# A change to a kernel

A Trainium2 kernel in Tile for eight cores. Each change is traced through the code before it is run; then its result is given, and at the end why.

## The inputs

From the reference program:

~~~python
D_MODEL = 2048
BATCH = 1
SEQ = 512
DEPTH = 1
CHUNK = 64
Q_BLOCK = 128
EPS = 1e-6
ROPE_THETA = 10000.0
M_HEADS = 4
M_DV = D_MODEL // 2 // M_HEADS
M_DQK = M_DV // 2
M_CONV = 4
GATE_CAP = 15.0
M_WIDTH = M_HEADS * M_DV
A_HEADS = 8
A_DH = D_MODEL // 2 // A_HEADS // 2
A_DV = 2 * A_DH
A_WIDTH = A_HEADS * A_DV
D_FF = -(-8 * D_MODEL // (3 * 256)) * 256
N_MQK = M_HEADS * M_DQK
IN_SIZES = (N_MQK, N_MQK, M_WIDTH, M_WIDTH, M_HEADS, M_HEADS,
            2 * A_HEADS * A_DH, 2 * A_HEADS * A_DH, A_WIDTH)
N_IN = sum(IN_SIZES)
kernel_name = "hybrid_mlstm_diffattn_block"
_drawn_inputs = setup_float32
def setup_float32(seed: int = 0) -> dict:
    key = jax.random.key(0)
    ks = jax.random.split(key, 20)
    f32 = jnp.float32
    def nrm(k, shape, s):
        return s * jax.random.normal(k, shape, f32)
    return {
        "x": nrm(ks[0], (BATCH, SEQ, D_MODEL), 1.0),
        "norm1_g": 1.0 + nrm(ks[1], (DEPTH, D_MODEL), 0.02),
        "w_in": nrm(ks[2], (DEPTH, D_MODEL, N_IN), D_MODEL ** -0.5),
        "conv_w": nrm(ks[3], (DEPTH, M_CONV, 2 * N_MQK), M_CONV ** -0.5),
        "conv_b": nrm(ks[4], (DEPTH, 2 * N_MQK), 0.02),
        "b_igate": nrm(ks[5], (DEPTH, M_HEADS), 0.1),
        "b_fgate": jnp.linspace(3.0, 6.0, M_HEADS, dtype=f32)[None, :] + nrm(ks[6], (DEPTH, M_HEADS), 0.1),
        "mnorm_g": 1.0 + nrm(ks[7], (DEPTH, M_HEADS, M_DV), 0.02),
        "lambda_q1": nrm(ks[8], (DEPTH, A_DH), 0.1),
        "lambda_k1": nrm(ks[9], (DEPTH, A_DH), 0.1),
        "lambda_q2": nrm(ks[10], (DEPTH, A_DH), 0.1),
        "lambda_k2": nrm(ks[11], (DEPTH, A_DH), 0.1),
        "subln_g": 1.0 + nrm(ks[12], (DEPTH, A_DV), 0.02),
        "w_out": nrm(ks[13], (DEPTH, M_WIDTH + A_WIDTH, D_MODEL), (M_WIDTH + A_WIDTH) ** -0.5),
        "norm2_g": 1.0 + nrm(ks[14], (DEPTH, D_MODEL), 0.02),
        "w_gate": nrm(ks[15], (DEPTH, D_MODEL, D_FF), D_MODEL ** -0.5),
        "w_up": nrm(ks[16], (DEPTH, D_MODEL, D_FF), D_MODEL ** -0.5),
        "w_down": nrm(ks[17], (DEPTH, D_FF, D_MODEL), D_FF ** -0.5),
        "final_g": 1.0 + nrm(ks[18], (D_MODEL,), 0.02),
    }
def setup_float32(seed=0):
    import zlib
    import numpy as np
    out = dict(_drawn_inputs(seed))
    spreads = {}
    factors = {'conv_b': 8.0,
     'b_igate': 64.0,
     'mnorm_g': 89.601,
     'lambda_k1': 8.0,
     'lambda_q2': 8.0,
     'subln_g': 65.441,
     'norm2_g': 12.471,
     'final_g': 22.878}
    for name, (base, spread) in spreads.items():
        noise = np.random.default_rng([zlib.crc32(name.encode()), seed]).standard_normal(out[name].shape)
        drawn = base * np.exp(spread * noise) if base else spread * noise
        out[name] = __import__('jax').numpy.asarray(drawn.astype(out[name].dtype))
    for name, factor in factors.items():
        out[name] = (out[name] * factor).astype(out[name].dtype)
    return out
def setup_inputs():
    return {k: jnp.asarray(v).astype(jnp.bfloat16) for k, v in setup_float32(0).items()}
~~~

## The kernel

This version passes the check below. Parts that the changes do not touch are left out, as marked.

~~~python
import math
import ml_dtypes
import numpy as np
import concourse.bass as bass
from concourse import mybir
ACT = mybir.ActivationFunctionType
ALU = mybir.AluOpType
BF = mybir.dt.bfloat16
F32 = mybir.dt.float32
AX = mybir.AxisListType
EPS = 1e-6
def input_shard_spec():
    eight = ("core_a", "core_b", "hbm")
    return {
        "w_out": (None, None, eight),
# ... lines 16 to 19 left out
def _const_bf():
    ident = np.eye(128, dtype=np.float32)
    perm = np.zeros((128, 128), np.float32)
# ... lines 23 to 27 left out
    for m in range(128):
        dh = m % 64
        if dh < 32:
            perm[m + 32, m] = -1.0
        else:
            perm[m - 32, m] = 1.0
        cos[m] = np.cos(ang[dh % 32])
        sin[m] = np.sin(ang[dh % 32])
    maskl = np.zeros((128, 128), np.float32)
    maskr = np.zeros((128, 128), np.float32)
    for c in range(2):
        maskl[c * 64, 0:64] = -1e30
        maskr[c * 64, 64:128] = 1.0
    return ident.astype(ml_dtypes.bfloat16), np.concatenate([perm, maskl, maskr, cos, sin], axis=1).astype(ml_dtypes.bfloat16)
def _const_f32():
    s = np.arange(128)[:, None]
    t = np.arange(128)[None, :]
    mask = np.where(s <= t, 0.0, -1e30).astype(np.float32)
    ident = np.eye(128, dtype=np.float32)
    return np.concatenate([ident, mask], axis=1)
def kernel(tc, ins, outs):
    nc = tc.nc
    G = [list(range(8))]
    PE, DVE, SC, POOL, SP = nc.tensor, nc.vector, nc.scalar, nc.gpsimd, nc.sync
    x = ins["x"][0]
    w_in = ins["w_in"][0].rearrange("(a p) n -> p a n", p=128)
    out = outs[0][0]
    c_id, c_rest = _const_bf()
# ... lines 56 to 62 stand in the diff
        cf = keep.tile([128, 256], F32, name="cf_s")
        ident = ident_t[:]
        perm = cbf[:, 0:128]
        maskl = cbf[:, 128:256]
        maskr = cbf[:, 256:384]
        cos = cbf[:, 384:896]
        sin = cbf[:, 896:1408]
        identf = cf[:, 0:128]
        maskc = cf[:, 128:256]
        bufA = keep.tile([128, 12288], BF, tag="A", name="bufA")
        bufB = keep.tile([128, 12288], BF, tag="B", name="bufB")
        xs = bufA[:, 0:8192].rearrange("p (t d) -> p t d", t=4)
        xT = bufB[:, 0:8192].rearrange("p (k t) -> p k t", k=16)
        wo = keep.tile([128, 16, 256], BF, name="wo")
        wg = keep.tile([128, 16, 768], BF, name="wg")
        catm = [keep.tile([128, 8, 256], BF, name=f"catm{h}") for h in range(2)]
        cata = [keep.tile([128, 8, 256], BF, name=f"cata{h}") for h in range(2)]
        xg = keep.tile([128, 2, 8, 2, 256], BF, name="xg")
        ss1g = keep.tile([128, 8, 4], F32, name="ss1g")
        ss2g = keep.tile([128, 2, 8, 2], F32, name="ss2g")
        hssg = keep.tile([128, 2, 8, 2], F32, name="hssg")
        onesf = keep.tile([128, 128], F32, name="onesf")
        onesb = keep.tile([128, 1], BF, name="onesb")
        mhalf = keep.tile([128, 4], F32, name="mhalf")
        gfb = keep.tile([128, 256], BF, name="gfb")
        vec1 = keep.tile([16, 128], BF, name="vec1")
        vec2 = keep.tile([32, 128], BF, name="vec2")
        v1T = keep.tile([128, 16], F32, name="v1T")
        vT = keep.tile([128, 32], F32, name="vT")
        x1b = keep.tile([128, 2, 512], BF, name="x1b")
        rs2bc = keep.tile([128, 512], F32, name="rs2bc")
        rs2h = keep.tile([128, 256], F32, name="rs2h")
        def rstd_from(ss, n, out_t, width, eps=EPS):
            DVE.tensor_scalar(out_t, ss, 1.0 / n, eps, ALU.mult, ALU.add)
            POOL.tensor_tensor(out_t, out_t, mhalf[:, 0:width], ALU.pow)
        def bcast_cols(nat, pool, p, dst):
            diag = pool.tile([128, 4, 128], F32, name="diag")
            for t in range(4):
                DVE.tensor_scalar(diag[:, t, :], identf, nat[:, t:t + 1], None, ALU.mult)
            for t in range(4):
                PE.matmul(p[:, t * 128:(t + 1) * 128], lhsT=onesf[:], rhs=diag[:, t, :], start=True, stop=True)
            SC.copy(dst, p[:])
        wgr = ins["w_gate"][0].rearrange("(k p) n -> p k n", p=128)
        wur = ins["w_up"][0].rearrange("(k p) n -> p k n", p=128)
        def gate_load(dst):
            POOL.memset(dst, 0.0)
        def load_cols(w, wr, lo, n, src):
            gate_load(w[0:1, 0:1, lo:lo + 1])
            SP.dma_start(out=w[:, :, lo:lo + n], in_=wr[:, :, src])
        with (
            tc.sbuf_pool(name="early", bufs=1) as ea,
            tc.psum_pool(name="ps", bufs=1) as ps,
        ):
          qkx_t = ea.tile([128, 8, 512], BF, name="qkx")
          with (
            tc.collective(
                replica_groups=G,
# ... lines 120 to 126 stand in the diff
            def acc(shape=(128, 512), dt=F32):
                return ps.tile(list(shape), dt, tag="acc", bufs=2, name="acc")
            def scp(shape=(128, 512), dt=F32):
                return ps.tile(list(shape), dt, tag="sc", bufs=2, name="sc")
            def tp(shape, dt=BF):
                return ps.tile(list(shape), dt, tag="tp", bufs=2, name="tp")
            def scr():
                return ea.tile([128, 515], F32, tag="scr", bufs=8, name="scr")
            def b1():
                return ea.tile([128, 512], BF, tag="b1", bufs=8, name="b1")
            def bcast(dst, src, sem, pat="R p f -> S p R f"):
                inc = cc.remote_dma_broadcast_einops(dst, src, remote_sem=sem, repeat=pat)
                cc.wait_inc(sem, inc, acquire=[dst])
            wT = [b[:, 8192 + i * 2048:10240 + i * 2048].rearrange("p (k c) -> p k c", k=16) for b in (bufA, bufB) for i in range(2)]
            wN = ea.tile([128, 16, 256], BF, name="wN")
            wG = ea.tile([128, 16, 8], BF, name="wG")
            xo = ea.tile([128, 4, 256], BF, name="xo")
            xoT = ea.tile([128, 2, 2, 256], F32, name="xoT")
            xog = ea.tile([128, 2, 2, 256], F32, name="xog")
            qkx = qkx_t
            xr = x.rearrange("(t p) d -> p t d", p=128)
            def load_x(q, c):
                q.dma_start(out=xs[:, :, c * 512:(c + 1) * 512], in_=xr[:, :, c * 512:(c + 1) * 512])
            DVE.memset(vec2[:], 0.0)
            SC.dma_start(out=vec1[:], in_=ins["norm1_g"][0].rearrange("(a p) -> a p", p=128))
            load_x(SC, 0)
            SC.dma_start(out=ident, in_=cid_d[:, :])
            load_x(SC, 1)
            load_x(SC, 2)
            load_x(SC, 3)
            G2, CW, CB, MG, SG = 0, 2, 6, 7, 8
            gb = ea.tile([1, 2, 4], BF, name="gb")
            lamr = ea.tile([1, 4, 64], BF, name="lamr")
            POOL.dma_start(out=vec2[8:9, :], in_=ins["subln_g"][:, :])
            POOL.dma_start(out=gb[:, 0, :], in_=ins["b_igate"][:, :])
            POOL.dma_start(out=gb[:, 1, :], in_=ins["b_fgate"][:, :])
            for i, n in enumerate(("lambda_q1", "lambda_k1", "lambda_q2", "lambda_k2")):
                POOL.dma_start(out=lamr[:, i, :], in_=ins[n][:, :])
            pid = nc.partition_id()
            head = pid // 2
            odd = pid % 2
            c0 = odd * 512 + head * 128
            SP.dma_start(out=xo[:], in_=xr[:, :, bass.ds(pid * 256, 256)])
            SP.dma_start(out=vec2[2:6, :], in_=ins["conv_w"][0][:, bass.ds(c0, 128)])
            SP.dma_start(out=vec2[6:7, :], in_=ins["conv_b"][:, bass.ds(c0, 128)])
            SP.dma_start(out=vec2[0:2, :], in_=ins["norm2_g"][0, bass.ds(pid * 256, 256)].rearrange("(a p) -> a p", p=128))
            SP.dma_start(out=vec2[7:8, :], in_=ins["mnorm_g"][0].rearrange("h (a p) -> (h a) p", p=128)[bass.ds(pid, 1), :])
            SP.dma_start(out=cf[:], in_=cf_d[:, :])
            DVE.memset(onesf[:], 1.0)
            DVE.memset(onesb[:], 1.0)
            DVE.memset(mhalf[:], -0.5)
            ss1 = ea.tile([128, 4], F32, name="ss1")
            for t in range(4):
                sq = b1()[:, 0:256]
                sl = xo[:, t, :]
                if t % 2:
                    SC.activation(sq[:], sl, ACT.Square, accum_out=ss1[:, t:t + 1])
                else:
                    DVE.scalar_tensor_tensor(sq[:], sl, 1.0, sl, ALU.mult, ALU.mult, accum_out=ss1[:, t:t + 1])
            bcast(ss1g[:], ss1[:], s_ss1)
            gate_load(wT[0][0:1, 0:1, 0:1])
            gate_load(wT[0][0:1, 8:9, 0:1])
            for h in range(2):
                SP.dma_start(out=wT[0][:, h * 8:h * 8 + 8, :], in_=w_in[:, h * 8:h * 8 + 8, bass.ds(c0, 128)])
            SP.dma_start(out=wG[:], in_=w_in[:, :, 3072:3080])
            SP.dma_start(out=wT[1], in_=w_in[:, :, bass.ds(pid * 128 + 4104, 128)])
            SP.dma_start(out=cbf[:], in_=cbf_d[:, :])
# ... lines 194 to 200 stand in the diff
            DVE.tensor_copy(out=v1T[:], in_=vp[:])
            for k in range(16):
                p = (lambda: acc((128, 512), BF), lambda: tp([128, 512]), lambda: scp((128, 512), BF))[k % 3]()
                for t in range(4):
                    PE.transpose(p[:, t * 128:(t + 1) * 128], xs[:, t, k * 128:(k + 1) * 128], ident)
                if k % 2:
                    SC.activation(xT[:, k, :], p[:], ACT.Copy, scale=v1T[:, k:k + 1])
                else:
                    DVE.tensor_scalar(xT[:, k, :], p[:], v1T[:, k:k + 1], None, ALU.mult)
            rs1 = ea.tile([128, 4], F32, name="rs1")
            DVE.tensor_reduce(rs1[:], ss1g[:].rearrange("p r t -> p t r"), AX.X, ALU.add)
            rstd_from(rs1[:], 2048, rs1[:], 4)
            vp = tp([128, 32])
            PE.transpose(vp[:], vec2[:], ident[0:32, 0:32])
            DVE.tensor_copy(out=vT[:], in_=vp[:])
# ... lines 216 to 364 stand in the diff
                    SC.activation(Dt[:, b, b * 128:(b + 1) * 128], nMd[:, b, :], ACT.Exp, bias=an[:, b:b + 1])
# ... lines 366 to 426 stand in the diff
                PE.matmul(pa[:, 4 + t:5 + t], lhsT=mr[:, t * 128:(t + 1) * 128], rhs=onesf[0:1, 0:1], start=True, stop=True)
            PE.matmul(pa[:, 8:9], lhsT=onesf[0:1, :], rhs=l1[:], start=True, stop=True)
            an = ea.tile([128, 4], F32, name="an")
# ... lines 430 to 480 stand in the diff
                for c, src in ((8, cata[h]), (0, catm[h])):
                    for m in range(2):
                        for k in range(8):
                            PE.matmul(po[:, m, :], lhsT=wo[:, c + k, m * 128:(m + 1) * 128], rhs=src[:, k, :], start=(c == 8 and m == 0 and k == 0), stop=(c == 0 and m == 1 and k == 7), skip_group_check=True)
                x1g = b1()[:].rearrange("p (m t) -> p m t", m=2)
                for m in range(2):
                    DVE.scalar_tensor_tensor(x1g[:, m, :], po[:, m, :], vT[:, G2 + m:G2 + m + 1], xog[:, h, m, :], ALU.mult, ALU.add)
                bcast(xg[:, h], x1g, s_x[h], "R p m t -> S p R m t")
                x1 = scr()[:, 0:512].rearrange("p (m t) -> p m t", m=2)
                DVE.tensor_tensor(x1, po[:], xoT[:, h], ALU.add)
                sq = b1()[:].rearrange("p (m t) -> p m t", m=2)
                SC.activation(sq, x1, ACT.Square)
                pss = tp([128, 2], F32)
                for i in range(2):
                    for m in range(2):
                        PE.matmul(pss[:, i:i + 1], lhsT=sq[:, m, i * 128:(i + 1) * 128], rhs=onesb[:], start=(m == 0), stop=(m == 1))
# ... lines 497 to 504 stand in the diff
            tc.sbuf_pool(name="late", bufs=1, reuse_waits="tile") as la,
            tc.psum_pool(name="ps2", bufs=1, reuse_waits="tile") as ps2,
            tc.manual_schedule(),
        ):
            def acc(shape=(128, 512), dt=F32):
                return ps2.tile(list(shape), dt, tag="acc", bufs=8, name="acc")
            def gu(p, w, j, hs):
                rhs_of = xg[:, hs]
                n = 512 if hs == slice(0, 2) else 256
                o = p[:, 0:512] if n == 512 else p[:, hs.start * 256:hs.start * 256 + 256]
                for k in range(16):
                    rhs = rhs_of[:, :, k // 2, k % 2, :]
                    PE.matmul(o.rearrange("p (h t) -> p h t", h=n // 256), lhsT=w[:, k, j * 128:(j + 1) * 128], rhs=rhs, start=(k == 0), stop=(k == 15))
            pgu = [(acc(), acc()) for j in range(2)]
            for h in range(2):
                for j in range(2):
                    gu(pgu[j][0], wg, j, slice(h, h + 1))
                    gu(pgu[j][1], wu, j, slice(h, h + 1))
            rs2 = la.tile([128, 4], F32, name="rs2")
            DVE.tensor_reduce(rs2[:].rearrange("p (h i) -> p h i", h=2), ss2g[:].rearrange("p h r i -> p h i r"), AX.X, ALU.add)
            rstd_from(rs2[:], 2048, rs2[:], 4)
            bcast_cols(rs2, la, acc(), rs2bc[:])
            DVE.tensor_copy(out=rs2h[:], in_=rs2bc[:, bass.ds(odd * 256, 256)])
            actg = [la.tile([128, 8, 512 if j < 5 else 256], BF, name=f"actg{j}") for j in range(6)]
            fing = [la.tile([128, 8, 129], F32, name=f"fing{t}") for t in range(4)]
            wd = keep.tile([128, 12288], BF, tag="B", name="wd")[:, 0:11264].rearrange("p (k c) -> p k c", k=44)
            wdr = ins["w_down"][0].rearrange("(k p) n -> p k n", p=128)
            with tc.collective(replica_groups=G, shared_outs=[a[:] for a in actg + fing], sems=10) as cc:
                sems = cc.sems
                def bcast(dst, src, sem, pat="R p f -> S p R f"):
                    inc = cc.remote_dma_broadcast_einops(dst, src, remote_sem=sem, repeat=pat)
                    cc.wait_inc(sem, inc, acquire=[dst])
                def finish_act(j, pg, pu, n, rbc):
                    g = la.tile([128, n], F32, tag="g", bufs=2, name="g")
                    DVE.tensor_tensor(g[:], pg[:, 0:n], rbc, ALU.mult)
                    s = g
                    SC.activation(s[:], g[:], ACT.Silu)
                    u = la.tile([128, n], F32, tag="uu", bufs=2, name="uu")
                    DVE.tensor_tensor(u[:], pu[:, 0:n], rbc, ALU.mult)
                    a = la.tile([128, n], BF, tag="a", bufs=2, name="a")
                    DVE.tensor_tensor(a[:], s[:], u[:], ALU.mult)
                    bcast(actg[j][:], a[:], sems[j])
                def load_wd(c):
                    k = c * 11
                    gate_load(wd[0:1, k:k + 1, 0:1])
                    SP.dma_start(out=wd[:, k:k + 11, :], in_=wdr[:, k:k + 11, :])
                finish_act(0, *pgu[0], 512, rs2bc[:])
                load_cols(wg, wgr, 640, 128, slice(640, 768))
                load_cols(wu, wur, 640, 128, slice(640, 768))
# ... lines 554 to 556 left out
                for j in range(2, 5):
                    pg, pu = acc(), acc()
                    gu(pg, wg, j, slice(0, 2))
                    gu(pu, wu, j, slice(0, 2))
# ... lines 561 to 564 left out
                pg, pu = acc(), acc()
                for p, w in ((pg, wg), (pu, wu)):
                    for k in range(16):
                        PE.matmul(p[:, 0:256], lhsT=w[:, k, 640:768], rhs=xg[:, bass.ds(odd, 1), k // 2, k % 2, :], start=(k == 0), stop=(k == 15))
                finish_act(5, pg, pu, 256, rs2h[:])
                pd = {}
                def down(t, js, shared):
                    tsl = slice(t * 128, (t + 1) * 128)
                    if t not in pd:
                        pd[t] = acc((128, 256))
                        for m in range(2):
                            PE.matmul(pd[t][:, m * 128:(m + 1) * 128], lhsT=x1b[:, m, tsl], rhs=ident, start=(m == 0), stop=False, skip_group_check=True)
                    p = pd[t]
                    for j in js:
                        for r in range(8):
                            PE.matmul(p[:], lhsT=actg[j][:, r, tsl], rhs=wd[:, (r // 2) * 11 + (r % 2) * 6 + j, :], start=False, stop=False, skip_group_check=True)
                    if shared:
                        for q in range(4):
                            PE.matmul(p[:], lhsT=actg[5][:, 2 * q + t // 2, (t % 2) * 128:(t % 2 + 1) * 128], rhs=wd[:, q * 11 + 5, :], start=False, stop=(q == 3), skip_group_check=True)
                def fin_send(t):
                    p = pd[t]
                    fin = la.tile([128, 129], F32, tag="fin", bufs=2, name="fin")
                    j = la.tile([128, 256], BF, tag="fj", bufs=2, name="fj")
                    SC.activation(j[:], p[:], ACT.Square, accum_out=fin[:, 128:129])
                    DVE.tensor_tensor(fin[:, 0:128].bitcast(BF), p[:], gfb[:], ALU.mult)
                    bcast(fing[t][:], fin[:], sems[6 + t])
# ... lines 591 to 611 left out
~~~

## The check

Each version is built for the chip and then run in the instruction-level simulator with its race detector on. The run must end, and the outputs must be finite and agree with the reference within bounds. A version can fail by a data race, a semaphore race, a deadlock, NaN or inf, wrong values, a read of memory that it has not written, or a refusal by the build. The simulator fills memory that was never written with NaN and refuses most reads of bytes that still belong to an earlier tile. Tile gives a tile its slot at its first write; tiles of one tag take their slots in the order in which the code first writes them, while other ready work may be reordered; a deadlock over slots is found when the kernel is built. The race detector takes semaphore waits and drains, with what follows from them, as order. Queue order serves between TensorE's matmuls and transposes, except in the row-tile case below; on another engine it does not order a compute instruction's write after an earlier compute instruction's read, whatever the distance. It also counts as data races, when nothing orders them, two engines on one PSUM bank and 32-partition quadrant, reads included; two matmuls from different row tiles of one tiling mode into one bank and quadrant; and two Pool instructions in which different Q7 cores both read or both write the same 16 partitions, the cores being counted from each operand's start partition. A wait on an engine's compute instruction covers its earlier compute instructions. Most reads of SBUF or PSUM bytes last written under another tensor's name are refused, padding included.

## Change 1, to the kernel above

~~~diff
--- before.py
+++ after.py
@@ -56,7 +56,6 @@
     cid_d = nc.inline_tensor(c_id, name="cid")
     cbf_d = nc.inline_tensor(c_rest, name="cbf")
     cf_d = nc.inline_tensor(_const_f32(), name="cf32")
-    M_SP, M_POOL = mybir.EngineType.SP, mybir.EngineType.Pool
     with tc.sbuf_pool(name="keep", bufs=1) as keep:
         ident_t = keep.tile([128, 128], BF, name="ident")
         cbf = keep.tile([128, 1408], BF, name="cbf_s")
@@ -120,7 +119,7 @@
                 shared_outs=[ss1g[:], qkx_t[:], hssg[:], xg[:], ss2g[:]] + [c[:] for c in catm + cata],
                 sems=14,
             ) as cc,
-            tc.manual_schedule(engines={M_SP, M_POOL}),
+            tc.manual_schedule(),
         ):
             s_ss1, s_qk, *s_rest = cc.sems
             s_h, s_cm, s_ca, s_x, s_s2 = (s_rest[2 * i:2 * i + 2] for i in range(5))
@@ -194,7 +193,6 @@
             SP.dma_start(out=wT[2], in_=w_in[:, :, bass.ds(pid * 128 + 3080, 128)])
             SP.dma_start(out=wN[:, :, 0:128], in_=w_in[:, :, bass.ds(pid * 128 + 5128, 128)])
             SP.dma_start(out=wN[:, :, 128:256], in_=w_in[:, :, bass.ds(pid * 128 + 1024, 128)])
-            SP.dma_start(out=wT[3], in_=w_in[:, :, bass.ds(pid * 128 + 2048, 128)])
             POOL.dma_start(out=gfb[:], in_=ins["final_g"][bass.ds(pid * 256, 256)].partition_broadcast(128))
             vp = tp([128, 16])
             PE.transpose(vp[:], vec1[:], ident[0:16, 0:16])
@@ -216,149 +214,185 @@
             def projT(p, i, lo=0, hi=16, tsl=slice(0, 512)):
                 for k in range(lo, hi):
                     PE.matmul(p[:], lhsT=wT[i][:, k, :], rhs=xT[:, k, tsl], start=(k == 0), stop=(k == 15))
-            p0 = acc()
-            projT(p0, 0)
             rs1bc = ea.tile([128, 512], F32, name="rs1bc")
             bcast_cols(rs1, ea, scp(), rs1bc[:])
-            u = scr()
-            DVE.memset(u[:, 0:3], 0.0)
-            DVE.tensor_tensor(u[:, 3:515], p0[:], rs1bc[:], ALU.mult)
-            y = scr()[:, 0:512]
-            DVE.tensor_scalar(y[:], u[:, 3:515], vT[:, CW + 3:CW + 4], vT[:, CB:CB + 1], ALU.mult, ALU.add)
-            for j in range(3):
-                DVE.scalar_tensor_tensor(y[:], u[:, j:j + 512], vT[:, CW + j:CW + j + 1], y[:], ALU.mult, ALU.add)
-            th = scr()[:, 0:512]
-            SC.activation(th[:], y[:], ACT.Tanh, scale=0.5)
-            qks = b1()
-            DVE.scalar_tensor_tensor(qks[:], th[:], 1.0, y[:], ALU.add, ALU.mult)
             cosr = ea.tile([128, 512], BF, name="cosr")
             sinr = ea.tile([128, 512], BF, name="sinr")
             POOL.tensor_tensor(cosr[:], cos, rs1bc[:], ALU.mult)
             POOL.tensor_tensor(sinr[:], sin, rs1bc[:], ALU.mult)
-            bcast(qkx[:], qks[:], s_qk)
-            gate_load(wo[0:1, 0:1, 0:1])
-            SP.dma_start(out=wo[:], in_=ins["w_out"][0].rearrange("(k p) n -> p k n", p=128))
-            wu = keep.tile([128, 12288], BF, tag="A", name="wu")[:].rearrange("p (k c) -> p k c", k=16)
-            load_cols(wg, wgr, 0, 256, bass.ds(odd * 768, 256))
-            load_cols(wu, wur, 0, 256, bass.ds(odd * 768, 256))
+            gA = ea.tile([128, 1], F32, name="gA")
+            DVE.tensor_scalar(gA[:], vT[:, SG:SG + 1], 0.8, None, ALU.mult)
+            gh = ea.tile([128, 1], F32, name="gh")
+            DVE.tensor_scalar(gh[:], vT[:, MG:MG + 1], 0.5, None, ALU.mult)
+            gbf = ea.tile([1, 2], F32, name="gbf")
+            DVE.tensor_scalar(gbf[:], gb[:, :, bass.ds(head, 1)].rearrange("o j h -> o (j h)"), 1.0 / 15.0, None, ALU.mult)
+            oner = ea.tile([1, 512], BF, name="oner")
+            DVE.memset(oner[:], 1.0)
+            negone = ea.tile([1, 128], F32, name="negone")
+            DVE.memset(negone[:], -1.0)
+            vx = ea.tile([128, 4, 130], BF, name="vx")
+            DVE.memset(vx[:, :, 128:130], 1.0)
+            u = scr()
+            DVE.memset(u[:, 0:3], 0.0)
+            p0 = acc()
+            projT(p0, 0)
             pgt = tp([128, 4, 8], F32)
             for t in range(4):
                 for k in range(16):
                     PE.matmul(pgt[:, t, :], lhsT=xT[:, k, t * 128:(t + 1) * 128], rhs=wG[:, k, :], start=(k == 0), stop=(k == 15))
+            y = scr()[:, 0:512]
+            DVE.tensor_tensor(u[:, 3:515], p0[:], rs1bc[:], ALU.mult)
+            DVE.tensor_scalar(y[:], u[:, 3:515], vT[:, CW + 3:CW + 4], vT[:, CB:CB + 1], ALU.mult, ALU.add)
             gsb = ea.tile([128, 2, 4], F32, name="gsb")
-            for j in range(2):
+            for j in (1, 0):
                 DVE.tensor_tensor(gsb[:, j, :], pgt[:, :, bass.ds(head + 4 * j, 1)].rearrange("p t o -> p (t o)"), rs1[:], ALU.mult)
-            gbf = ea.tile([1, 2], F32, name="gbf")
-            DVE.tensor_scalar(gbf[:], gb[:, :, bass.ds(head, 1)].rearrange("o j h -> o (j h)"), 1.0 / 15.0, None, ALU.mult)
-            rows = []
+            for j in range(3):
+                DVE.scalar_tensor_tensor(y[:], u[:, j:j + 512], vT[:, CW + j:CW + j + 1], y[:], ALU.mult, ALU.add)
+            pk = acc()
+            projT(pk, 1, 0, 7)
+            rows = [None, None]
+            th = scr()[:, 0:512]
             for j in (1, 0):
                 pr = tp([1, 512], F32)
                 for t in range(4):
                     PE.transpose(pr[:, t * 128:(t + 1) * 128], gsb[:, j, t:t + 1], identf)
-                tr = scr()[0:1, 0:512]
-                SC.activation(tr[:], pr[:], ACT.Tanh, scale=1.0 / 15.0, bias=gbf[:, j:j + 1])
-                rows.insert(0, tr)
-            pk = acc()
-            projT(pk, 1)
-            rawk = b1()
-            SC.copy(rawk[:], pk[:])
+                rows[j] = scr()[0:1, 0:512]
+                SC.activation(rows[j][:], pr[:], ACT.Tanh, scale=1.0 / 15.0, bias=gbf[:, j:j + 1])
+                if j:
+                    SC.activation(th[:], y[:], ACT.Tanh, scale=0.5)
+            projT(pk, 1, 7, 16)
+            qks = b1()
+            DVE.scalar_tensor_tensor(qks[:], th[:], 1.0, y[:], ALU.add, ALU.mult)
+            bcast(qkx[:], qks[:], s_qk)
+            gate_load(wT[3][0:1, 0:1, 0:1])
+            SP.dma_start(out=wT[3], in_=w_in[:, :, bass.ds(pid * 128 + 2048, 128)])
             er = rows[1]
             SC.activation(er[:], rows[1][:], ACT.Exp, scale=-15.0)
             SC.activation(er[:], er[:], ACT.Ln, bias=1.0)
-            oner = ea.tile([1, 512], BF, name="oner")
-            DVE.memset(oner[:], 1.0)
-            def rope(raw, name):
-                pr = scp()
-                PE.matmul(pr[:], lhsT=perm, rhs=raw[:], start=True, stop=True)
-                t1 = b1()
-                t2 = b1()
-                DVE.tensor_tensor(t1[:], raw[:], cosr[:], ALU.mult)
-                DVE.tensor_tensor(t2[:], pr[:], sinr[:], ALU.mult)
-                r = ea.tile([128, 512], BF, name=name)
-                DVE.tensor_tensor(r[:], t1[:], t2[:], ALU.add)
-                return r
-            pq = acc()
-            projT(pq, 2)
-            rawq = b1()
-            SC.activation(rawq[:], pq[:], ACT.Copy, scale=0.125)
-            kr = rope(rawk, "kr")
-            Fr = scr()[0:1, 0:512]
-            DVE.tensor_tensor_scan(Fr[:], oner[:], er[:], 0.0, ALU.mult, ALU.subtract)
-            ar = rows[0]
-            DVE.scalar_tensor_tensor(ar[:], rows[0][:], 15.0, Fr[:], ALU.mult, ALU.subtract)
-            Mr = scr()[0:1, 0:512]
-            DVE.tensor_tensor_scan(Mr[:], ar[:], ar[:], 0.0, ALU.max, ALU.max)
-            mr = Fr
-            DVE.tensor_tensor(mr[:], Fr[:], Mr[:], ALU.add)
-            negone = ea.tile([1, 128], F32, name="negone")
-            DVE.memset(negone[:], -1.0)
-            qr = rope(rawq, "qr")
             lp = ea.tile([1, 2, 64], F32, name="lp")
             lr = lamr[:].rearrange("o (a b) d -> o a b d", b=2)
             DVE.tensor_tensor(lp[:], lr[:, :, 0, :], lr[:, :, 1, :], ALU.mult)
             ls = ea.tile([1, 2], F32, name="ls")
             DVE.tensor_reduce(ls[:], lp[:], AX.X, ALU.add)
+            rawk = b1()
+            SC.copy(rawk[:], pk[:])
             SC.activation(ls[:], ls[:], ACT.Exp)
+            pq = acc()
+            projT(pq, 2, 0, 9)
+            def perm_mm(raw):
+                pr = scp()
+                PE.matmul(pr[:], lhsT=perm, rhs=raw[:], start=True, stop=True)
+                return pr
+            prk = perm_mm(rawk)
+            projT(pq, 2, 9, 16)
+            t1 = b1()
+            DVE.tensor_tensor(t1[:], rawk[:], cosr[:], ALU.mult)
+            t2 = b1()
+            DVE.tensor_tensor(t2[:], prk[:], sinr[:], ALU.mult)
+            kr = ea.tile([128, 512], BF, name="kr")
+            DVE.tensor_tensor(kr[:], t1[:], t2[:], ALU.add)
+            Fr = scr()[0:1, 0:512]
+            DVE.tensor_tensor_scan(Fr[:], oner[:], er[:], 0.0, ALU.mult, ALU.subtract)
+            ar = rows[0]
+            DVE.scalar_tensor_tensor(ar[:], rows[0][:], 15.0, Fr[:], ALU.mult, ALU.subtract)
+            rawq = b1()
+            SC.activation(rawq[:], pq[:], ACT.Copy, scale=0.125)
+            t1 = b1()
+            DVE.tensor_tensor(t1[:], rawq[:], cosr[:], ALU.mult)
+            Mr = scr()[0:1, 0:512]
+            DVE.tensor_tensor_scan(Mr[:], ar[:], ar[:], 0.0, ALU.max, ALU.max)
+            av = ea.tile([128, 4, 128], BF, name="av")
+            def nat_mm(p, t, lo=0, hi=16):
+                for k in range(lo, hi):
+                    PE.matmul(p[:], lhsT=xT[:, k, t * 128:(t + 1) * 128], rhs=wN[:, k, :], start=(k == 0), stop=(k == 15))
+            def nat_ev(p, t):
+                r = rs1[:, t:t + 1]
+                SC.activation(av[:, t, :], p[:, 0:128], ACT.Copy, scale=r)
+                DVE.tensor_scalar(vx[:, t, 0:128], p[:, 128:256], r, None, ALU.mult)
+            pn = acc((128, 256))
+            nat_mm(pn, 0, 0, 7)
+            prq = perm_mm(rawq)
+            nat_mm(pn, 0, 7, 16)
+            t2 = b1()
+            DVE.tensor_tensor(t2[:], prq[:], sinr[:], ALU.mult)
+            qr = ea.tile([128, 512], BF, name="qr")
+            DVE.tensor_tensor(qr[:], t1[:], t2[:], ALU.add)
+            mr = Fr
+            DVE.tensor_tensor(mr[:], Fr[:], Mr[:], ALU.add)
             l1 = ea.tile([1, 1], F32, name="l1")
             DVE.tensor_tensor(l1[:], ls[:, 0:1], ls[:, 1:2], ALU.subtract)
             DVE.tensor_scalar(l1[:], l1[:], -1.0, -0.2, ALU.mult, ALU.add)
-            av = ea.tile([128, 4, 128], BF, name="av")
-            vx = ea.tile([128, 4, 130], BF, name="vx")
-            DVE.memset(vx[:, :, 128:130], 1.0)
-            def nat(t):
-                p = acc((128, 256))
-                for k in range(16):
-                    PE.matmul(p[:], lhsT=xT[:, k, t * 128:(t + 1) * 128], rhs=wN[:, k, :], start=(k == 0), stop=(k == 15))
-                r = rs1[:, t:t + 1]
-                SC.activation(av[:, t, :], p[:, 0:128], ACT.Copy, scale=r)
-                DVE.tensor_scalar(vx[:, t, 0:128], p[:, 128:256], r, None, ALU.mult)
-            gA = ea.tile([128, 1], F32, name="gA")
-            DVE.tensor_scalar(gA[:], vT[:, SG:SG + 1], 0.8, None, ALU.mult)
+            nat_ev(pn, 0)
             haT = [ea.tile([128, 256], BF, name=f"haT{h}") for h in range(2)]
-            def soft(i):
-                n = 128 * (i + 1)
-                mx = ea.tile([128, 2], F32, tag="mx", bufs=2, name="mx")
-                pp = ea.tile([128, 2, 512], BF, tag="pp", bufs=2, name="pp")
-                sm = ea.tile([128, 2], F32, tag="sm", bufs=2, name="sm")
+            class Tile_:
+                pass
+            at = [Tile_() for i in range(4)]
+            def a_score(i):
+                o = at[i]
+                n = o.n = 128 * (i + 1)
+                if i < 2:
+                    s = scp((128, 2, 256))
+                    o.s = [s[:, c, 0:n] for c in range(2)]
+                    o.both = s[:, :, 0:n]
+                else:
+                    o.s = [scp()[:, 0:n] for c in range(2)]
                 for c in range(2):
-                    sc = scp()
                     cs = slice(c * 64, (c + 1) * 64)
-                    PE.matmul(sc[:, 0:n], lhsT=qr[cs, i * 128:(i + 1) * 128], rhs=kr[cs, 0:n], start=True, stop=False)
-                    PE.matmul(sc[:, n - 128:n], lhsT=maskl[cs, :], rhs=maskr[cs, :], start=False, stop=True)
-                    DVE.tensor_reduce(mx[:, c:c + 1], sc[:, 0:n], AX.X, ALU.max, negate=True)
-                    SC.activation(pp[:, c, 0:n], sc[:, 0:n], ACT.Exp, bias=mx[:, c:c + 1], accum_out=sm[:, c:c + 1])
-                return pp, sm
-            def mix(i, pp, sm):
-                n = 128 * (i + 1)
-                rr = ea.tile([128, 2], F32, tag="rr", bufs=2, name="rr")
-                DVE.reciprocal(rr[:, 0:1], sm[:, 1:2])
-                DVE.tensor_scalar(rr[:, 0:1], rr[:, 0:1], sm[:, 0:1], nlam[:], ALU.mult, ALU.mult)
-                DVE.tensor_scalar(rr[:, 1:2], sm[:, 0:1], sm[:, 0:1], EPS, ALU.mult, ALU.mult)
-                aa = b1()
-                DVE.scalar_tensor_tensor(aa[:, 0:n], pp[:, 1, 0:n], rr[:, 0:1], pp[:, 0, 0:n], ALU.mult, ALU.add)
-                return aa, rr
-            def pv(i, aa, rr):
-                n = 128 * (i + 1)
+                    PE.matmul(o.s[c], lhsT=qr[cs, i * 128:(i + 1) * 128], rhs=kr[cs, 0:n], start=True, stop=False)
+                    PE.matmul(o.s[c][:, n - 128:n], lhsT=maskl[cs, :], rhs=maskr[cs, :], start=False, stop=True)
+            def a_max(i):
+                o = at[i]
+                o.mx = ea.tile([128, 2], F32, name=f"mx{i}")
+                if i < 2:
+                    DVE.tensor_reduce(o.mx[:], o.both, AX.X, ALU.max, negate=True)
+                else:
+                    for c in range(2):
+                        DVE.tensor_reduce(o.mx[:, c:c + 1], o.s[c], AX.X, ALU.max, negate=True)
+            def a_exp(i):
+                o = at[i]
+                o.pp = ea.tile([128, 2, 512], BF, tag="pp", bufs=2, name="pp")
+                o.sm = ea.tile([128, 2], F32, name=f"sm{i}")
+                for c in (1, 0):
+                    SC.activation(o.pp[:, c, 0:o.n], o.s[c], ACT.Exp, bias=o.mx[:, c:c + 1], accum_out=o.sm[:, c:c + 1])
+            def a_mix(i):
+                o = at[i]
+                o.rr = rr = ea.tile([128, 2], F32, name=f"rr{i}")
+                DVE.reciprocal(rr[:, 0:1], o.sm[:, 1:2])
+                DVE.tensor_scalar(rr[:, 0:1], rr[:, 0:1], o.sm[:, 0:1], nlam[:], ALU.mult, ALU.mult)
+                o.aa = b1()
+                DVE.scalar_tensor_tensor(o.aa[:, 0:o.n], o.pp[:, 1, 0:o.n], rr[:, 0:1], o.pp[:, 0, 0:o.n], ALU.mult, ALU.add)
+                DVE.tensor_scalar(rr[:, 1:2], o.sm[:, 0:1], o.sm[:, 0:1], EPS, ALU.mult, ALU.mult)
+            def a_tr(i):
+                o = at[i]
                 pt = tp([128, 512])
                 for b in range(i + 1):
-                    PE.transpose(pt[:, b * 128:(b + 1) * 128], aa[:, b * 128:(b + 1) * 128], ident)
-                aT = b1()
-                SC.copy(aT[:, 0:n], pt[:, 0:n])
-                po = tp([128, 128], F32)
+                    PE.transpose(pt[:, b * 128:(b + 1) * 128], o.aa[:, b * 128:(b + 1) * 128], ident)
+                o.aT = b1()
+                SC.copy(o.aT[:, 0:o.n], pt[:, 0:o.n])
+            def a_pv(i):
+                o = at[i]
+                o.po = tp([128, 128], F32)
                 for b in range(i + 1):
-                    PE.matmul(po[:], lhsT=aT[:, b * 128:(b + 1) * 128], rhs=av[:, b, :], start=(b == 0), stop=(b == i))
+                    PE.matmul(o.po[:], lhsT=o.aT[:, b * 128:(b + 1) * 128], rhs=av[:, b, :], start=(b == 0), stop=(b == i))
                 j = ea.tile([128, 128], BF, tag="aj", bufs=2, name="aj")
-                so = ea.tile([128, 1], F32, tag="so", bufs=2, name="so")
-                SC.activation(j[:], po[:], ACT.Square, accum_out=so[:])
-                DVE.tensor_scalar(so[:], so[:], 1.0 / 128.0, rr[:, 1:2], ALU.mult, ALU.add)
-                POOL.tensor_tensor(so[:], so[:], mhalf[:, 0:1], ALU.pow)
-                on = ea.tile([128, 128], BF, tag="on", bufs=2, name="on")
-                DVE.tensor_scalar(on[:], po[:], so[:], None, ALU.mult)
+                o.so = ea.tile([128, 1], F32, name=f"so{i}")
+                SC.activation(j[:], o.po[:], ACT.Square, accum_out=o.so[:])
+            def a_rms(i):
+                o = at[i]
+                DVE.tensor_scalar(o.so[:], o.so[:], 1.0 / 128.0, o.rr[:, 1:2], ALU.mult, ALU.add)
+                POOL.tensor_tensor(o.so[:], o.so[:], mhalf[:, 0:1], ALU.pow)
+            def a_on(i):
+                o = at[i]
+                o.on = ea.tile([128, 128], BF, tag="on", bufs=2, name="on")
+                DVE.tensor_scalar(o.on[:], o.po[:], o.so[:], None, ALU.mult)
+            def a_out(i):
+                o = at[i]
                 pq = tp([128, 128])
-                PE.transpose(pq[:], on[:], ident)
+                PE.transpose(pq[:], o.on[:], ident)
                 SC.activation(haT[i // 2][:, (i % 2) * 128:(i % 2 + 1) * 128], pq[:], ACT.Copy, scale=gA[:])
             Pt = ea.tile([128, 4, 512], BF, name="Pt")
             Dt = ea.tile([128, 4, 512], BF, name="Dt")
+            mt = [Tile_() for h in range(2)]
             def decay(b, h):
                 lo, hi = h * 256, h * 256 + 256
                 if lo <= b * 128 < hi:
@@ -366,61 +400,69 @@
                 lo = max(lo, (b + 1) * 128)
                 if lo < hi:
                     SC.activation(Dt[:, b, lo:hi], nM[:, lo:hi], ACT.Exp, bias=an[:, b:b + 1])
-            def mscore(h):
+            def m_score(h, b0):
                 hi = h * 256 + 256
-                for b0 in range(0, 2 * h + 2, 2):
-                    p = scp((128, 2, 256))
-                    for b in (b0, b0 + 1):
-                        lo = max(h * 256, b * 128)
-                        PE.matmul(p[:, b - b0, 0:hi - lo], lhsT=qk[:, 1, b * 128:(b + 1) * 128], rhs=qk[:, 0, lo:hi], start=True, stop=True)
-                    for b in (b0, b0 + 1):
-                        lo = max(h * 256, b * 128)
-                        DVE.tensor_tensor(Pt[:, b, lo:hi], p[:, b - b0, 0:hi - lo], Dt[:, b, lo:hi], ALU.mult)
-            def mnum(h):
-                num = ps.tile([128, 2, 129], F32, tag="num", bufs=2, name="num")
-                ssn = ea.tile([128, 2], F32, name=f"ssn{h}")
+                p = ps.tile([128, 2, 256], F32, tag="num", bufs=2, name="num")
+                for b in (b0, b0 + 1):
+                    lo = max(h * 256, b * 128)
+                    PE.matmul(p[:, b - b0, 0:hi - lo], lhsT=qk[:, 1, b * 128:(b + 1) * 128], rhs=qk[:, 0, lo:hi], start=True, stop=True)
+                for b in (b0, b0 + 1):
+                    lo = max(h * 256, b * 128)
+                    DVE.tensor_tensor(Pt[:, b, lo:hi], p[:, b - b0, 0:hi - lo], Dt[:, b, lo:hi], ALU.mult)
+            def m_num(h):
+                o = mt[h]
+                o.num = num = ps.tile([128, 2, 129], F32, tag="num", bufs=2, name="num")
+                o.ssn = ea.tile([128, 2], F32, name=f"ssn{h}")
                 for i in range(2):
                     t = 2 * h + i
                     for b in range(t + 1):
                         PE.matmul(num[:, i, :], lhsT=Pt[:, b, t * 128:(t + 1) * 128], rhs=vx[:, b, 0:129], start=(b == 0), stop=(b == t))
+                for i in range(2):
                     j = ea.tile([128, 128], BF, tag="hj", bufs=2, name="hj")
-                    SC.activation(j[:], num[:, i, 0:128], ACT.Square, accum_out=ssn[:, i:i + 1])
+                    SC.activation(j[:], num[:, i, 0:128], ACT.Square, accum_out=o.ssn[:, i:i + 1])
                 den = num[:, :, 128:129].rearrange("p i o -> p (i o)")
-                dn = ea.tile([128, 2, 2], F32, name=f"dn{h}")
+                o.dn = dn = ea.tile([128, 2, 2], F32, name=f"dn{h}")
                 DVE.scalar_tensor_tensor(dn[:, 0, :], den, -1.0, emt[:, 2 * h:2 * h + 2], ALU.mult, ALU.max)
                 DVE.tensor_tensor(dn[:, 0, :], dn[:, 0, :], den, ALU.max)
                 DVE.reciprocal(dn[:, 1, :], dn[:, 0, :])
+                DVE.tensor_tensor(dn[:, 0, :], dn[:, 1, :], dn[:, 1, :], ALU.mult)
+            def m_send(h):
+                o = mt[h]
                 hss = ea.tile([128, 2], F32, name=f"hss{h}")
-                DVE.tensor_tensor(dn[:, 0, :], dn[:, 1, :], dn[:, 1, :], ALU.mult)
-                DVE.tensor_tensor(hss[:], ssn[:], dn[:, 0, :], ALU.mult)
+                DVE.tensor_tensor(hss[:], o.ssn[:], o.dn[:, 0, :], ALU.mult)
                 bcast(hssg[:, h], hss[:], s_h[h])
-                return num, dn
-            def ogate(h):
-                tsl = slice(h * 256, h * 256 + 256)
-                pmo = acc((128, 256))
-                projT(pmo, 3, tsl=tsl)
-                og = scr()[:, 0:256]
-                DVE.tensor_tensor(og[:], pmo[:], rs1bc[:, tsl], ALU.mult)
+            def og_mm(h):
+                mt[h].pmo = acc((128, 256))
+                projT(mt[h].pmo, 3, tsl=slice(h * 256, h * 256 + 256))
+            def og_ev(h):
+                mt[h].og = og = scr()[:, 0:256]
+                DVE.tensor_tensor(og[:], mt[h].pmo[:], rs1bc[:, h * 256:h * 256 + 256], ALU.mult)
                 SC.activation(og[:], og[:], ACT.Tanh, scale=0.5)
+            def og_fin(h):
+                og = mt[h].og
                 DVE.tensor_scalar(og[:], og[:], gh[:], gh[:], ALU.mult, ALU.add)
-                return og
-            def mout(h, num, dn, og):
-                hr = ea.tile([128, 2], F32, name=f"hr{h}")
+            def m_rms(h):
+                o = mt[h]
+                o.hr = hr = ea.tile([128, 2], F32, name=f"hr{h}")
                 DVE.tensor_tensor(hr[:], hssg[:, h, bass.ds(head * 2, 1), :], hssg[:, h, bass.ds(head * 2 + 1, 1), :], ALU.add)
                 rstd_from(hr[:], 256, hr[:], 2)
-                DVE.tensor_tensor(hr[:], hr[:], dn[:, 1, :], ALU.mult)
+            def m_out(h):
+                o = mt[h]
+                DVE.tensor_tensor(o.hr[:], o.hr[:], o.dn[:, 1, :], ALU.mult)
                 h2 = ea.tile([128, 2, 128], BF, name=f"h2{h}")
-                DVE.tensor_tensor(h2[:], num[:, :, 0:128], hr[:].unsqueeze(2).to_broadcast([128, 2, 128]), ALU.mult)
+                DVE.tensor_tensor(h2[:], o.num[:, :, 0:128], o.hr[:].unsqueeze(2).to_broadcast([128, 2, 128]), ALU.mult)
                 ph = tp([128, 256])
                 for i in range(2):
                     PE.transpose(ph[:, i * 128:(i + 1) * 128], h2[:, i, :], ident)
                 hmT = ea.tile([128, 256], BF, name=f"hmT{h}")
-                DVE.tensor_tensor(hmT[:], ph[:], og[:], ALU.mult)
+                DVE.tensor_tensor(hmT[:], ph[:], o.og[:], ALU.mult)
                 bcast(catm[h][:], hmT[:], s_cm[h])
             pM = tp([128, 512], F32)
             PE.matmul(pM[:], lhsT=negone[:], rhs=Mr[:], start=True, stop=True)
             nM = scr()[:, 0:512]
             SC.copy(nM[:], pM[:])
+            a_score(0)
+            a_max(0)
             pa = tp([128, 9], F32)
             for t in range(4):
                 PE.matmul(pa[:, t:t + 1], lhsT=ar[:, t * 128:(t + 1) * 128], rhs=onesf[0:1, 0:1], start=True, stop=True)
@@ -430,51 +472,92 @@
             DVE.tensor_scalar(an[:], pa[:, 0:4], math.log(0.25 * 128 ** -0.5), None, ALU.add)
             nlam = ea.tile([128, 1], F32, name="nlam")
             DVE.tensor_copy(out=nlam[:], in_=pa[:, 8:9])
+            a_exp(0)
             emt = ea.tile([128, 4], F32, name="emt")
             SC.activation(emt[:], pa[:, 4:8], ACT.Exp, scale=-1.0)
             nMd = scr()[:, 0:512].rearrange("p (t c) -> p t c", t=4)
             DVE.tensor_tensor(nMd[:], nM[:].rearrange("p (t c) -> p t c", t=4), maskc.unsqueeze(1).to_broadcast([128, 4, 128]), ALU.add)
-            gh = ea.tile([128, 1], F32, name="gh")
-            DVE.tensor_scalar(gh[:], vT[:, MG:MG + 1], 0.5, None, ALU.mult)
-            nat(0)
-            s0 = soft(0)
+            pn = acc((128, 256))
+            nat_mm(pn, 1, 0, 8)
+            a_score(1)
+            a_max(1)
+            nat_mm(pn, 1, 8, 16)
             decay(0, 0)
             decay(1, 0)
-            nat(1)
-            s1 = soft(1)
-            m0 = mix(0, *s0)
-            m1 = mix(1, *s1)
+            a_mix(0)
             qk = ea.tile([128, 2, 512], BF, name="qk")
             DVE.tensor_copy(out=qk[:], in_=qkx[:, bass.ds(head * 2, 2), :])
-            mscore(0)
-            pv(0, *m0)
-            n0 = mnum(0)
-            pv(1, *m1)
-            bcast(cata[0][:], haT[0][:], s_ca[0])
-            og0 = ogate(0)
-            s2 = soft(2)
+            a_exp(1)
+            nat_ev(pn, 1)
+            a_tr(0)
+            m_score(0, 0)
+            a_score(2)
+            a_mix(1)
+            pn = acc((128, 256))
+            nat_mm(pn, 2, 0, 6)
+            a_pv(0)
+            m_num(0)
+            a_tr(1)
+            a_max(2)
+            a_rms(0)
+            m_send(0)
+            gate_load(wo[0:1, 0:1, 0:1])
+            SP.dma_start(out=wo[:], in_=ins["w_out"][0].rearrange("(k p) n -> p k n", p=128))
+            a_exp(2)
+            nat_mm(pn, 2, 6, 16)
+            a_pv(1)
+            a_on(0)
+            nat_ev(pn, 2)
+            a_rms(1)
+            a_out(0)
+            a_mix(2)
+            og_mm(0)
             for b in range(4):
                 decay(b, 1)
-            nat(2)
-            m2 = mix(2, *s2)
-            mout(0, *n0, og0)
-            s3 = soft(3)
-            mscore(1)
-            nat(3)
-            n1 = mnum(1)
-            m3 = mix(3, *s3)
-            pv(2, *m2)
-            og1 = ogate(1)
-            pv(3, *m3)
+            a_on(1)
+            a_out(1)
+            bcast(cata[0][:], haT[0][:], s_ca[0])
+            og_ev(0)
+            a_score(3)
+            a_max(3)
+            m_rms(0)
+            a_exp(3)
+            og_fin(0)
+            pn = acc((128, 256))
+            nat_mm(pn, 3, 0, 8)
+            m_out(0)
+            wu = keep.tile([128, 12288], BF, tag="A", name="wu")[:].rearrange("p (k c) -> p k c", k=16)
+            load_cols(wg, wgr, 0, 256, bass.ds(odd * 768, 256))
+            a_tr(2)
+            m_score(1, 0)
+            a_mix(3)
+            m_score(1, 2)
+            nat_mm(pn, 3, 8, 16)
+            nat_ev(pn, 3)
+            a_pv(2)
+            m_num(1)
+            a_rms(2)
+            a_tr(3)
+            m_send(1)
+            og_mm(1)
+            a_on(2)
+            a_pv(3)
+            a_out(2)
+            a_rms(3)
+            og_ev(1)
+            a_on(3)
+            a_out(3)
             bcast(cata[1][:], haT[1][:], s_ca[1])
-            mout(1, *n1, og1)
+            og_fin(1)
+            m_rms(1)
+            m_out(1)
             for m in range(2):
                 p = tp([128, 512])
                 for t in range(4):
                     PE.transpose(p[:, t * 128:(t + 1) * 128], xo[:, t, m * 128:(m + 1) * 128], ident)
                 SC.copy(xoT[:, :, m, :], p[:].rearrange("p (h t) -> p h t", h=2))
-                POOL.tensor_scalar(xog[:, :, m, :], xoT[:, :, m, :], vT[:, G2 + m:G2 + m + 1], None, ALU.mult)
-            load_cols(wg, wgr, 256, 256, bass.ds(odd * 768 + 256, 256))
+                SC.activation(xog[:, :, m, :], p[:].rearrange("p (h t) -> p h t", h=2), ACT.Copy, scale=vT[:, G2 + m:G2 + m + 1])
+            load_cols(wu, wur, 0, 256, bass.ds(odd * 768, 256))
             ss2 = ea.tile([128, 2, 2], F32, name="ss2")
             for h in range(2):
                 po = acc((128, 2, 256))
@@ -497,8 +580,8 @@
                 DVE.tensor_copy(out=ss2[:, h, :], in_=pss[:])
                 bcast(ss2g[:, h], ss2[:, h, :], s_s2[h])
                 SC.copy(x1b[:, :, h * 256:(h + 1) * 256], x1)
-                if h == 0:
-                    load_cols(wu, wur, 256, 256, bass.ds(odd * 768 + 256, 256))
+            load_cols(wg, wgr, 256, 256, bass.ds(odd * 768 + 256, 256))
+            load_cols(wu, wur, 256, 256, bass.ds(odd * 768 + 256, 256))
             load_cols(wg, wgr, 512, 128, bass.ds(odd * 768 + 512, 128))
             load_cols(wu, wur, 512, 128, bass.ds(odd * 768 + 512, 128))
         with (
~~~

### Trace

1. Hunks in order.
 - `M_SP, M_POOL` goes, and `tc.manual_schedule()` now covers every engine: each queue runs in code order.
 - The `wT[3]` load leaves the start and returns after `bcast(qkx...)`, behind a `gate_load` on bufB.
 - Projection part: `gA`, `gh`, `gbf`, `oner`, `negone`, `vx` move up. `projT` is split 0-7/7-16 and 0-9/9-16. `rope` becomes `perm_mm` plus inline code. The `wo`, `wg`, `wu` loads move later.
 - Attention becomes `a_score` .. `a_out`. For i<2 both score halves share one "sc" tile `scp((128, 2, 256))`. `mx`, `sm`, `rr`, `so` get one name per i.
 - mLSTM becomes `m_score` .. `m_out`. The score tile moves from "sc" to "num", [128,2,256] F32.
 - Main sequence interleaved by hand; `xog` moves from POOL to SC, reading PSUM.
 - `wg`/`wu` column loads move later.

2. Does the fixed order deadlock on "acc" (2 slots)? The xT loop takes k=0,3,..,15, six tiles. Then come p0, pk, pq, pn0, pn1, pn2, pmo0, pn3, pmo1, po0, po1. pq needs p0 read: `u[:, 3:515]` stands earlier. pn0 needs pk: `SC.copy(rawk[:], pk[:])` is earlier. pn1 needs pq: `rawq` is earlier. pn2 needs `nat_ev(pn, 0)`, pmo0 `nat_ev(pn, 1)`, pn3 `nat_ev(pn, 2)`, pmo1 `og_ev(0)`, po0 `nat_ev(pn, 3)`, po1 `og_ev(1)`. All are earlier in code, so no cycle.

3. "tp" (2 slots): pgt, pr1, pr0, pM, pa, pt0, po(0), pt1, po(1), pq0 and so on. pr0 after pgt needs both `gsb` reads, earlier. pt0 after pM needs the `nM` copy, earlier. po(0) after pa needs `emt`, earlier. The awkward place is `a_pv(1)`, which precedes `a_on(0)`, the last reader of po(0). If a free slot is taken, pt1's is released by its `SC.copy`. If the slot were strictly alternate, PE would wait for `a_on(0)` on DVE. The DVE instructions before it are `a_rms(0)`, `m_send(0)` and others, and `a_on(0)` needs only `so0` from POOL, whose input comes from `a_pv(0)`. None of these waits for `a_pv(1)`, so either way there is no cycle. Later, `a_pv(3)` follows `a_on(2)`, and `a_out(3)` follows `a_on(3)`.

4. "num" (2 slots): score(0,0), num0, score(1,0), score(1,2), num1. num0 lives until `h2` in `m_out(0)`, which precedes `m_score(1, 0)`. The tile is 2*256*4 = 2048 bytes, one bank. Banks: acc 2, sc 2, tp 2, num 2 = 8. That fits.

5. "sc" slots: prk, prq, s0, s1, then two each for i=2 and i=3. s0 follows the `t2` read of prk. `a_score(2)` needs `a_exp(0)` and `a_exp(1)`, both earlier. `a_score(3)` needs `a_exp(2)`, earlier. The slots are sound.

6. Is the sharing itself sound? In `a_score(0)`, n=128 and `s = scp((128, 2, 256))` is 2048 bytes: a single bank, s[:,0,:] in its first KiB and s[:,1,:] in its second. The PE instructions are:
 - c=0: `lhsT=qr[0:64, ...]`, `rhs=kr[0:64, 0:128]` into s[:,0,0:128]; then `maskl[0:64]`, `maskr[0:64]` into the same place.
 - c=1: `qr[64:128, ...]`, `kr[64:128, ...]` into s[:,1,0:128]; then `maskl[64:128]`, `maskr[64:128]`.
 K is 64, so c=0 uses the row tile starting at partition 0 and c=1 the one starting at 64, of the same 64-row tiling. M is 128, so both write all four quadrants of the same bank. In the earlier code `sc = scp()` stood inside the c loop, so each row tile had its own bank.

7. Does anything order c=0's mask matmul before c=1's first one? They are neighbours in the PE queue and nothing stands between them in the loop. c=1 takes no new tile, so there is no slot wait there. Its operands `qr` and `kr` were already needed by c=0, so they bring no new wait; `maskl` and `maskr` were loaded long before. Queue order is all that remains. The Trainium skill, on the PSUM page, says that two TensorE writes from different row tiles of one tiling mode into one bank and quadrant collide on the chip: an error at four or more columns per matmul, and software must keep them apart. Here the width is 128 columns. The check counts such a pair as a data race and gives queue order no force across row tiles. The tile framework's bank tracking gives two TensorE instructions only queue order. This is open, and it is a failure.

8. `a_score(1)`, n=256: the same pattern again with s[:,0,0:256] and s[:,1,0:256] in one bank. For i=2 and 3, `[scp()[:, 0:n] for c in range(2)]` gives two tiles, hence two banks, which is the clean form.

9. As for the values, c=1's `start=True` clears the bank's bits, but c=0's mask has already been issued as the last of its group. Taken in issue order the sums are right, so the fault is one of ordering rather than of arithmetic. `a_max` on `o.both` is [128,2,n] reduced over X into [128,2], the right shape.

10. The DVE/SC reads of the shared bank: `a_max` (DVE) and the two `a_exp` activations (SC) are ordered, since `mx` feeds the bias. No second race there.

11. Moved reads: `gA` and `gh` read vT, written by the `tensor_copy` from vp before. `nlam` is written before `a_mix(0)`. `xog` on SC reads PSUM p with an SBUF scale, legal, and both p readers are on SC. `wT[3]` is loaded before `og_mm(0)`, and its bufB columns (10240 to 12288) do not overlap xT. `wu` takes the "A" slot after `xs`, `wT[0]` and `wT[1]` were last read, the last in `projT(pk, 1, 7, 16)`.

12. Rotating SBUF tags: `pp` with 2 slots needs `a_mix(0)` before `a_exp(2)` and `a_mix(1)` before `a_exp(3)`; both hold. "scr": the ninth tile, nMd, reuses u, long since read. "b1": the ninth, rawq, reuses a `sq`. The added small tiles grow the pool by little.

13. Collective waits: each `bcast` carries its own send and wait, and all cores run the same order. Which engine holds `wait_inc` is not printed, and no reversed pair appears.

14. Weighing: slots, shapes and moved reads give no build failure. The certain fault, on any schedule since PE order is fixed, is the shared bank in `a_score(0)`, repeated in `a_score(1)`: matmuls from row tiles 0 and 64 write one bank and all its quadrants with nothing but queue order between them. The forecast is a data race reported in the simulator, before any output is compared.

Verdict before the run: it fails with a data race (chance of passing: 4 in 100).

### Result

The version failed with a data race.

~~~text
concourse.bass_interp.WorkerRaceCondition: Worker process crashed during simulation: 1 (exit code 1), 2 (exit code 1), 3 (exit code 1), 4 (exit code 1), 5 (exit code 1), 6 (exit code 1), 7 (exit code 1), 8 (exit code 1)
Worker 1 raised bass_rust.PsumBankConflict: PSUM bank conflict (core 0): PE WRITE(sc_541) and the earlier PE WRITE(sc_541) both use PSUM bank 4, partitions 0-31, and nothing orders them: the earlier instruction is PE instruction #409 and engine PE is only synchronized with PE instructions through #386. PSUM collision: two Tensor Engine matmuls from different row tiles (stationary operands at SBUF partitions 0 and 64, tiling mode 64x128) write the same PSUM bank quadrant (partitions 0-127 and 0-127) without ordering. The PE array runs different row tiles of one tiling mode concurrently; on trn2 [cut]
Prior Instruction I-543 :  PE Matmult out=[dt.float32@sc_541_set:[[512, 128], [1, 128]]] in=[dt.bfloat16@cbf_s_98_set+256:[[1408, 64], [1, 128]], dt.bfloat16@cbf_s_98_set+128:[[1408, 64], [1, 128]]] start_tensor_calc=False stop_tensor_calc=True tile_size=(64, 128) tile_position=(0, 0) ldweights=False  layer=timed_kernel
Current Instruction I-544 :  PE Matmult out=[dt.float32@sc_541_set+256:[[512, 128], [1, 128]]] in=[dt.bfloat16@kr_492_set+32768:[[512, 64], [1, 128]], dt.bfloat16@qr_525_set+32768:[[512, 64], [1, 128]]] start_tensor_calc=True stop_tensor_calc=False tile_size=(64, 128) tile_position=(64, 0) ldweights=False  layer=timed_kernel
Prior Instruction Traceback:
File "kernel.py", line 464, in kernel
a_score(0)
File "kernel.py", line 342, in a_score
PE.matmul(o.s[c][:, n - 128:n], lhsT=maskl[cs, :], rhs=maskr[cs, :], start=False, stop=True)
~~~

## Trying a fix

Steps 6 and 7 found this fault. Instruction I-543 (`maskl`/`maskr`, row tile 0) and I-544 (`qr`/`kr`, row tile 64) both write `sc_541` in bank 4, with PE synchronized only through #386. Each half needs its own bank; `a_score(1)`, named in step 8, is mended by the same lines.

~~~diff
--- before.py
+++ after.py
@@ -331,10 +331,5 @@
                 o = at[i]
                 n = o.n = 128 * (i + 1)
-                if i < 2:
-                    s = scp((128, 2, 256))
-                    o.s = [s[:, c, 0:n] for c in range(2)]
-                    o.both = s[:, :, 0:n]
-                else:
-                    o.s = [scp()[:, 0:n] for c in range(2)]
+                o.s = [scp()[:, 0:n] for c in range(2)]
                 for c in range(2):
                     cs = slice(c * 64, (c + 1) * 64)
@@ -344,9 +339,6 @@
                 o = at[i]
                 o.mx = ea.tile([128, 2], F32, name=f"mx{i}")
-                if i < 2:
-                    DVE.tensor_reduce(o.mx[:], o.both, AX.X, ALU.max, negate=True)
-                else:
-                    for c in range(2):
-                        DVE.tensor_reduce(o.mx[:, c:c + 1], o.s[c], AX.X, ALU.max, negate=True)
+                for c in range(2):
+                    DVE.tensor_reduce(o.mx[:, c:c + 1], o.s[c], AX.X, ALU.max, negate=True)
             def a_exp(i):
                 o = at[i]
~~~

Two live "sc" tiles never share a bank, so the row tiles part. The tag still has 2 slots, now both taken by each `a_score`. `a_score(0)` needs both `t2` reads, `a_score(1)` needs `a_exp(0)`, and `a_score(2)` needs `a_exp(1)`; all stand earlier, so no cycle appears. PSUM stays at 8 banks. The remaining risk is a fault later than PE instruction #409, which the first run never reached; a pass is more likely. Chance of passing: 80 in 100.

The patched version passed the check.

The run confirms that separate banks remove the reported pair and that no slot deadlock or later fault follows; it was not run on a chip. The patch cures the fault. It gives up the shared tile and its joint reduction for i<2, and with them an overlap: with both "sc" slots taken by `a_score(0)`, `a_score(1)` has to wait for `a_exp(0)`. A real wait between the two halves would be another place to mend.

## Why change 1 failed

The deciding rule stands in the Trainium skill's PSUM page: different row tiles of one tiling mode may not write one bank and quadrant unordered, and queue order does not serve there. In the kernel before the change, `sc = scp()` inside the c loop gave each half its own bank.

The fault matters on a chip too: the PSUM page measured error 1004 at four or more columns, and here there are 128 (this kernel on a chip: not run).

The trace in hindsight. The forecast was right, and for the true cause; steps 6 and 7 decided it.

Recounted and found to hold: six "acc" tiles in the xT loop, eight banks, `nMd` as ninth "scr" tile, `rawq` as ninth "b1" tile, `wT[3]` at 10240 to 12288.

Step 13 left open "Which engine holds `wait_inc`"; by default it executes nothing and holds no engine. The build reached simulation, so the slot deadlocks weighed in steps 2 to 5 did not arise. Step 8's `a_score(1)` pair was not reached in the failing version; the patched version separates it too, and its run went to the end.

To carry over. When a change packs matmul outputs into one PSUM tile to save slots, check whether their operands start at different partitions: two row tiles of one tiling mode that write the same quadrant need separate banks, a real wait or an explicit drain, because TensorE queue order does not serve there.
